# A change to a kernel

A Trainium2 kernel in Tile. Each change is traced through the code before it is run; then its result is given, and at the end why.

## The inputs

From the reference program:

~~~python
D_MODEL = 1024
BATCH = 1
SEQ = 512
DEPTH = 1
CHUNK = 128
A_GROUPS = 8
A_WIDTH = 1024
A_GROUP_DIM = A_WIDTH // A_GROUPS
N_HEADS = 8
N_KV_HEADS = 2
HEAD_DIM = 128
IDX_HEADS = 8
IDX_DIM = 64
TOPK_MAX = 256
Q_BLOCK = 128
ROPE_THETA = 500000.0
ROT_DIM = HEAD_DIM // 4
IDX_ROT_DIM = IDX_DIM // 4
D_FF = -(-8 * D_MODEL // (3 * 256)) * 256
EPS = 1e-6
NEG_INF = -1e30
IN_SIZES = (A_WIDTH, A_WIDTH, N_HEADS * HEAD_DIM, N_KV_HEADS * HEAD_DIM,
            N_KV_HEADS * HEAD_DIM, IDX_HEADS * IDX_DIM, IDX_DIM, IDX_HEADS,
            D_MODEL, D_MODEL)
IN_COLS = sum(IN_SIZES)
kernel_name = "hybrid_gated_gmlp_dsa_block"
_drawn_inputs = setup_inputs
def setup_inputs(seed: int = 0) -> dict:
    key = jax.random.key(seed)
    ks = jax.random.split(key, 24)
    f32 = jnp.float32
    nrm = lambda k_, shape, scale: jax.random.normal(k_, shape, f32) * scale
    d = D_MODEL
    x = jax.random.normal(ks[0], (BATCH, SEQ, d), f32)
    c = jax.random.normal(ks[1], (BATCH, d), f32)
    offset = jax.random.randint(ks[2], (BATCH, 1), 0, 1024, dtype=jnp.int32)
    positions = offset + jnp.arange(SEQ, dtype=jnp.int32)[None, :]
    return {
        "x": x,
        "c": c,
        "positions": positions,
        "w_ada": nrm(ks[3], (DEPTH, d, 6 * d), 0.5 * d ** -0.5),
        "b_ada": nrm(ks[4], (DEPTH, 6 * d), 0.02),
        "norm1_g": 1.0 + nrm(ks[5], (DEPTH, d), 0.02),
        "w_in": nrm(ks[6], (DEPTH, d, IN_COLS), d ** -0.5),
        "gmlp_ln_g": 1.0 + nrm(ks[7], (DEPTH, A_WIDTH), 0.02),
        "gmlp_ln_b": nrm(ks[8], (DEPTH, A_WIDTH), 0.02),
        "gmlp_w_s": nrm(ks[9], (DEPTH, A_GROUPS, CHUNK, CHUNK), 0.5 * CHUNK ** -0.5),
        "gmlp_b_s": 1.0 + nrm(ks[10], (DEPTH, A_GROUPS, CHUNK), 0.02),
        "idx_k_ln_g": 1.0 + nrm(ks[11], (DEPTH, IDX_DIM), 0.02),
        "idx_k_ln_b": nrm(ks[12], (DEPTH, IDX_DIM), 0.02),
        "w_proj_a": nrm(ks[13], (DEPTH, A_WIDTH, d), A_WIDTH ** -0.5),
        "w_proj_b": nrm(ks[14], (DEPTH, N_HEADS * HEAD_DIM, d), (N_HEADS * HEAD_DIM) ** -0.5),
        "w_out": nrm(ks[15], (DEPTH, d, d), d ** -0.5),
        "norm2_g": 1.0 + nrm(ks[16], (DEPTH, d), 0.02),
        "w_ffn_in": nrm(ks[17], (DEPTH, d, 2 * D_FF), d ** -0.5),
        "w_ffn_out": nrm(ks[18], (DEPTH, D_FF, d), D_FF ** -0.5),
        "final_norm_g": 1.0 + nrm(ks[19], (d,), 0.02),
    }
def setup_inputs(seed=0):
    import zlib
    import numpy as np
    out = dict(_drawn_inputs(seed))
    spreads = {}
    factors = {'b_ada': 2.858,
     'norm1_g': 8.0,
     'gmlp_ln_g': 8.0,
     'gmlp_ln_b': 8.0,
     'gmlp_b_s': 8.0,
     'idx_k_ln_g': 8.0,
     'idx_k_ln_b': 8.0,
     'norm2_g': 8.0,
     'final_norm_g': 2.837}
    for name, (base, spread) in spreads.items():
        noise = np.random.default_rng([zlib.crc32(name.encode()), seed]).standard_normal(out[name].shape)
        drawn = base * np.exp(spread * noise) if base else spread * noise
        out[name] = __import__('jax').numpy.asarray(drawn.astype(out[name].dtype))
    for name, factor in factors.items():
        out[name] = (out[name] * factor).astype(out[name].dtype)
    return out
~~~

## The kernel

This version passes the check below. Parts that the changes do not touch are left out, as marked.

~~~python
import math
from collections import deque
from contextlib import ExitStack
import concourse.bass as bass
import concourse.tile as tile
from concourse import mybir
from concourse._compat import with_exitstack
F32 = mybir.dt.float32
F32R = mybir.dt.float32r
I32 = mybir.dt.int32
AF = mybir.ActivationFunctionType
OP = mybir.AluOpType
AX = mybir.AxisListType
S = 512
D = 1024
DFF = 2816
# ... lines 17 to 20 left out
TAKEN = -3.39e38
NEG = -1e30
KZ = ([0, 1, 2, 3, 4, 5, 6, 7, 12, 13, 20], [8, 9, 10, 11, 16, 17, 18, 19, 14, 15, 21])
# ... lines 24 to 45 left out
def block_kernel(ctx: ExitStack, tc: tile.TileContext, x, x_t, w_in,
# ... lines 47 to 49 left out
    T, V, A, P, SY = nc.tensor, nc.vector, nc.scalar, nc.gpsimd, nc.sync
    ctx.enter_context(tc.manual_schedule())
    tiny = ctx.enter_context(tc.tile_pool(name="tiny", bufs=1))
    base = ctx.enter_context(tc.tile_pool(name="base", bufs=1))
    psum = ctx.enter_context(tc.tile_pool(name="psum", bufs=1, space=bass.MemoryType.PSUM))
# ... lines 55 to 58 left out
        at, o = {}, 0
# ... lines 60 to 64 left out
    w_in, w_ffn_in, w_ffn_out = (packed(*a) for a in ((w_in, "w_in"), (w_ffn_in, "w_ffn_in"), (w_ffn_out, "w_ffn_out")))
    w_pa, w_pb, w_o = (packed(*a) for a in ((w_proj_a, "w_proj_a"), (w_proj_b, "w_proj_b"), (w_out, "w_out")))
    HOME = {f"S2_{k}": 192 * (1 - k % 2) for k in range(8)} | {"E2": 0, "E3": 192, "E4": 0, "E7": 192, "E1": 0}
    def at_line(pool, tag, dims, dt, name, off=0):
        n = math.prod(dims)
        pad = 256 if tag == "E6" else (256 - HOME[tag]) % 256 or 192 if tag in HOME else 0
        t = pool.tile([128, n + pad // 4], dt, name=name, tag=tag, bufs=1)
        o = (off - HOME.get(tag, 0)) % 256 // 4
        letters = "abcd"[:len(dims)]
        return t[:, o:o + n].rearrange(f"p ({' '.join(letters)}) -> p {' '.join(letters)}",
                                       **dict(zip(letters[1:], dims[1:])))
    def bank(k, name="bank"):
        return (two[0] if k > 5 else psum).tile([128, 512], F32, name=name, tag=f"b{k}", bufs=1)
    def f(ap):
        return ap.bitcast(F32)
    def rows_bcast(vec, n):
        return bass.AP(tensor=vec.tensor, offset=vec.offset, ap=[[0, 128], [1, n]])
    def mm3(o, wl, rl, start, stop, **kw):
        (wh, wlo), (rh, rlo) = wl, rl
        T.matmul(o, wh, rh, start=start, stop=False, **kw)
        T.matmul(o, wh, rlo, start=False, stop=False, **kw)
        T.matmul(o, wlo, rh, start=False, stop=stop, **kw)
    stream, wseq, chunk = [], [], {}
    st = dict(prep=0, limit=1 << 30)
    RAWB = 3
    last_raw = {}
    mrot = [0, 0]
    def add_w(src, kts, c0, n, lo=None, where=None):
        stream.append(dict(kind="w", src=src, kts=kts, c0=c0, n=n, lo=lo or V, where=where))
        wseq.append(len(stream) - 1)
        return len(stream) - 1
    def add_m(dma, fn, early=False, mid=True):
        stream.append(dict(kind="m", fn=fn, dma=dma, early=early, mid=not early and mid))
        return len(stream) - 1
    def issue(i):
        e = stream[i]
        if e["kind"] == "m" and e["early"]:
            k = mrot[0]
            mrot[0] += 1
            raw = s2pair(k % 8, F32).rearrange("p a n -> p (a n)")
        elif i in last_raw:
            raw = last_raw[i]()
# ... lines 107 to 113 stand in the diff
            raw = base.tile([128, 1024], F32, name="raw", tag="raw", bufs=RAWB)
        e["raw"] = raw
        if e["kind"] == "m":
            e["dma"](raw)
            return
        k0, nk, n = e["kts"][0], len(e["kts"]), e["n"]
        e["view"] = lambda t: t[:, :nk * n].rearrange("p (j n) -> p j n", j=nk)
        SY.dma_start(raw[:, :nk * n], e["src"](k0, nk, e["c0"] if isinstance(e["c0"], tuple) else ((e["c0"], n),)))
        if i in W1[2:7]:
            load_xt(W1.index(i) + 1)
    def prep(i):
        e = stream[i]
        if e["kind"] == "m":
# ... lines 127 to 129 left out
        if e["where"] is None:
            hi = base.tile([128, 1024], F32R, name="hi", tag="hi", bufs=3)
            lo = base.tile([128, 1024], F32R, name="lo", tag="lo", bufs=3)
        elif isinstance(e["where"], tuple):
            hi, lo = (at_line(base, t, (1024,), F32R, "wx") for t in e["where"])
        else:
            t = at_line(ffn[0], e["where"], (2, 1024), F32R, "wx", 128 * (e["where"] in ("E1", "E6")))
            hi, lo = t[:, 0], t[:, 1]
# ... lines 138 to 141 left out
            e["lo"].tensor_sub(lo[:, :m], e["raw"][:, :m], f(hi[:, :m]))
        chunk[i] = (e["view"](hi), e["view"](lo))
    def ensure(upto):
        upto = min(upto, len(stream) - 1, st["limit"] - 1)
        while True:
            for i in range(st["prep"], min(st["prep"] + 16, len(stream), st["limit"])):
                if "raw" in stream[i]:
                    continue
                if room(i):
                    issue(i)
                elif stream[i]["kind"] == "w" or not stream[i]["mid"]:
                    break
            if st["prep"] > upto:
                break
            prep(st["prep"])
            st["prep"] += 1
# ... lines 158 to 167 left out
    def get(i, ahead=2):
        k = wseq.index(i)
        ensure(wseq[min(k + ahead, len(wseq) - 1)])
        return chunk[i]
# ... lines 172 to 179 left out
    mid = mid_stack.enter_context(tc.tile_pool(name="mid", bufs=1))
# ... lines 181 to 185 left out
    vmid = mid_stack.enter_context(tc.tile_pool(name="vmid", bufs=1))
# ... lines 187 to 189 left out
    base.tile([128, 16], F32, name="fill")
    def s2pair(k, dt=F32R, name="s2"):
        return at_line(base, f"S2_{k}", (2, S), dt, f"{name}{k}")
    G1 = tiny.tile([128, 2, 8], F32, name="G1")
# ... lines 194 to 199 left out
    def mod_row(s, kt):
# ... lines 201 to 205 left out
        scale, init = ((1.0, bsh1), (n1c[:, k], bsc1), (1.0, bsh2), (n2c[:, k], bsc2), (1.0, bg1), (1.0, bg2))[s]
# ... lines 207 to 212 left out
        def fn(raw, n=2):
# ... lines 214 to 232 left out
    def group(src, c0, n=256, K=8, mods=None, pool=False, where=None, nm=1, mraw="A2"):
        ids = []
        for k0 in range(0, K, 4):
            ids.append(add_w(src, list(range(k0, min(K, k0 + 4))), c0, n,
                             P if pool == 2 or pool and k0 % 8 == 0 else V, where.pop(0) if where else None))
            for _ in range(nm if isinstance(nm, int) else nm[k0 // 4]):
                m = next(mods, None) if mods is not None else None
                if m is not None:
                    add_m(*m, mid=mods is mm_ and mraw)
        return ids
    W1M, W1 = [], []
    mods1 = [iter([mod_row(0, kt), mod_row(1, kt)]) for kt in range(8)]
    for c in "00w11w22w33w44w55w66w77w":
        if c == "w":
            W1.append(add_w(w_in, [len(W1)], ((3072, 256), (2048, 512)), 768, "later"))
        else:
            W1M.append(add_m(*next(mods1[int(c)]), True))
    W_Q = [group(w_in, 3584 + 256 * g) for g in range(2)]
    W_VKI = [add_w(w_in, kts, ((3328, 256), (4096, 72)), 328) for kts in ([0, 1, 2], [3, 4, 5], [6, 7])]
    W_Q += [group(w_in, 2048 + 256 * g) for g in range(2, 4)]
    def mods_mid():
        for kt in range(8):
            yield gate1_row(kt)
        for s in (2, 3):
# ... lines 257 to 274 stand in the diff
    wh = ["E5", "E1", "E0", "E6"]
    W_F = [group(w_ffn_in, c, where=wh) for c in (0, DFF)]
    st["limit"] = len(stream)
    wsum = {n: dram.tile([11 * 128, 512], F32, name=f"wsum{n}") for n in (1, 2, 3, 4)}
    W_Z = {}
# ... lines 280 to 282 left out
    def add_z(key):
        W_Z[key] = []
        for c in range(NZ):
            if key in wsum:
                src, k0, c0 = (lambda k0, nk, _, key=key, c=c: wsum_at(key, c)), 2 * c, 0
            else:
                src, k0, c0 = w_ffn_out, KZ[key[0]][2 * c], key[1] * 512
            W_Z[key].append(add_w(src, [k0, k0 + 1][:1 + (c < 5)], c0, 512,
                                  where=("S2_4", "S2_5") if (key, c) == ((1, 1), NZ - 1) else None))
    for key in ((0, 0), 1, 2, (1, 0), 3, 4, (1, 1)):
# ... lines 293 to 342 left out
    sm = tiny.tile([128, 64], F32, name="sm")
# ... lines 344 to 350 left out
    lng, lnb, wrow = half_sum[:, 16:24], half_sum[:, 24:32], gcol[:, 16:24]
# ... lines 352 to 355 left out
        P.affine_select(ident, ident, pattern=[[-sgn, 128]], compare_op=OP.is_ge, fill=0.0, base=0,
                        channel_multiplier=sgn)
    P.memset(gcol, 0.0)
    def t512(name, dt=F32):
        return base.tile([128, 512], dt, name=name, tag="t512", bufs=3)
    def rstd(dst, src, n, scale):
        P.tensor_scalar(dst, src, scale, EPS, op0=OP.mult, op1=OP.add)
        P.tensor_tensor(dst, dst, mhalf[:, :n], op=OP.pow)
    def split(hi, lo, src):
        A.activation(hi, src, AF.Copy)
        V.tensor_sub(lo, src, f(hi))
# ... lines 367 to 369 left out
    ch = chain.append
# ... lines 371 to 378 left out
        ch(lambda pi=pi, which=which: V.scalar_tensor_tensor(ang, which, -TWO_PI[pi], ang, op0=OP.mult, op1=OP.add))
    for cmp, sgn in ((OP.is_gt, -1.0), (OP.is_lt, 1.0)):
        ch(lambda cmp=cmp, sgn=sgn: V.tensor_scalar(t0, ang, -sgn * math.pi, sgn * 2 * math.pi, op0=cmp, op1=OP.mult))
# ... lines 382 to 408 left out
        for _ in range(n):
# ... lines 410 to 414 left out
        V.tensor_scalar(b_, b_, 1.0, None, op0=OP.add)
# ... lines 416 to 418 left out
    base.tile([128, D], F32, name="home", tag="gate", bufs=1)
# ... lines 420 to 430 left out
    hT = [(hw[kt // 4][:, kt % 4], hw[2 + kt // 4][:, kt % 4]) for kt in range(8)]
# ... lines 432 to 439 left out
        A.activation(hfs[kt], v, AF.Identity, scale=g, bias=sh)
# ... lines 441 to 446 left out
        for _ in range(n):
# ... lines 448 to 451 left out
    for _ in range(12):
# ... lines 453 to 457 left out
        A.activation(junk, xt[i], AF.Square, accum_out=ss1[:, i:i + 1])
# ... lines 459 to 504 left out
        hi, lo = chunk[W1[kt]]
# ... lines 506 to 509 left out
        wl = [(hi[:, 0, m * 128:(m + 1) * 128], lo[:, 0, m * 128:(m + 1) * 128]) for m in range(6)]
        hh, hl = hT[kt]
        kw = dict(skip_group_check=True)
# ... lines 513 to 542 left out
    two.append(ctx.enter_context(tc.tile_pool(name="two", bufs=1, space=bass.MemoryType.PSUM)))
# ... lines 544 to 547 left out
    def rope_a(key, v, kind, m, t0=0):
# ... lines 549 to 556 left out
    class Packed:
# ... lines 558 to 565 left out
        def gather(self):
# ... lines 567 to 569 left out
        def fetch(self):
            t = at_line(base, "S2_4", (2, S), F32, "pk") if self.rows < 64 else mid.tile(
                [128, 2, S], F32, name="pk", tag="G0", bufs=1)
# ... lines 573 to 580 left out
        def turn(self):
# ... lines 582 to 584 left out
        def put(self):
            self.q.dma_start(self.d[1], self.a)
        def scatter(self):
# ... lines 588 to 591 left out
    mid.tile([128, 16], F32, name="pad")
# ... lines 593 to 616 left out
    def h_block(key):
        kh, th = {"A11": (0, 0), "A21": (0, 1), "A12": (1, 0), "A22": (1, 1),
# ... lines 619 to 632 left out
        mid.tile([128, 4, 256], F32, name="home", tag=("k_hi", "k_lo")[n], bufs=1)
    kk = []
    def k_tiles():
        kk.extend(mid.tile([128, 2, S], F32R, name=t, tag=t, bufs=1) for t in ("k_hi", "k_lo"))
    k_pl = mid.tile([128, 2, 128], F32, name="k_pl")
    def k_b(h):
        if not kk:
            k_tiles()
        split(kk[0][:, h], kk[1][:, h], kf[:, h])
        A.activation(k_pl[:, h], kf[:, h, :128], AF.Copy)
# ... lines 643 to 648 left out
    vmid.tile([128, 1024], F32, name="home", tag="L", bufs=1)
    mid.tile([128, 32], F32, name="fill")
# ... lines 651 to 653 left out
        for tk in range(4):
            A.activation(kit[:, tk], pv[tk][:, 256:320], AF.Copy)
        for tk in range(4):
# ... lines 657 to 659 left out
        for tk in range(4):
# ... lines 661 to 663 left out
        for tk in range(4):
# ... lines 665 to 667 left out
        for tk in range(4):
# ... lines 669 to 675 left out
        for tk in range(4):
            T.transpose(kp[0][:, tk * 128:(tk + 1) * 128], kin[:, tk], ident)
    def ki_a():
        p = kp[0]
        kr.append(mid.tile([128, S], F32, name="kr", tag="A1", bufs=1))
        A.activation(kr[0], p, AF.Identity, scale=igc, bias=ibc)
# ... lines 682 to 685 left out
    sco = [mid.tile([128, (i + 1) * 128], F32, name=f"sco{i}", tag=f"sco{i}", bufs=1) for i in range(4)]
# ... lines 687 to 689 left out
    def idx_mm(u):
        i, h = u
        n = (i + 1) * 128
        p = bank(4 + ibank[0] % 4, "idx")
# ... lines 694 to 697 left out
        T.matmul(p[:, :n], t, ki_hi[:, :n], start=True, stop=False)
        T.matmul(p[:, :n], t, ki_lo[:, :n], start=False, stop=True)
        ip[u] = p
    def idx_acc(u):
        i, h = u
        n = (i + 1) * 128
        rl = t512("rl")
        A.activation(rl[:, :n], ip[u][:, :n], AF.Relu, scale=0.125)
        if h == 0:
            V.tensor_scalar(sco[i], rl[:, :n], wi[:, i, 0:1], None, op0=OP.mult)
        else:
            V.scalar_tensor_tensor(sco[i], rl[:, :n], wi[:, i, h:h + 1], sco[i], op0=OP.mult, op1=OP.add)
        if h == 7:
            masks.append(i)
    def causal(i, fill):
# ... lines 713 to 735 stand in the diff
            if per_chunk:
                per_chunk()
            hi, lo = get(i, ahead)
            kts = stream[i]["kts"]
            for j, kt in enumerate(kts):
                for m in range(2):
                    cc = slice(m * 128, (m + 1) * 128)
                    mm3(pb[m][:, t0:], (hi[:, j, cc], lo[:, j, cc]), tuple(t[:, t0:] for t in rhs[kt]), kt == 0,
                        kt == K - 1)
                if midway and j == 1:
                    midway()
            if step:
                step()
            if i == W_PB[3][-1]:
                sec_tasks(True)
            if i == ids[-1]:
                evac(pb)
            if post:
                post()
            sec_tasks()
    def opt_a_mm(o, tk, hi, lo, kts, lhs, K, first=True):
# ... lines 757 to 760 left out
    def nbanks():
        GB_[0] ^= 1
        return (0, 1) if GB_[0] else (2, 3)
# ... lines 764 to 798 left out
    def vki():
        pv.extend(bank(b, f"pv{i}") for i, b in enumerate((4, 5, 2, 3)))
        for ci, i in enumerate(W_VKI):
            q_tasks()
            hi, lo = get(i)
            kts = stream[i]["kts"]
            for tk in range(4):
                for j, kt in enumerate(kts):
                    a = tuple(t[:, tk * 128:(tk + 1) * 128] for t in hT[kt])
                    mm3(pv[tk][:, :328], a, (hi[:, j], lo[:, j]), kt == 0, kt == 7)
# ... lines 809 to 813 left out
    def q_evac(g):
        def ev(pb):
            for m in range(2):
                if g < 2:
                    A.activation(qif[g][:, m, 128:], pb[m][:, 128:], AF.Copy)
                else:
                    A.activation(qf[g][:, m], pb[m], AF.Copy)
# ... lines 821 to 851 stand in the diff
        opt_b(W_Q[g], 8, hT, ((6, 7), (0, 1), (0, 1), (2, 3))[g], q_evac(g), q_tasks, q_post, q_mid, t0=0 if g > 1 else 128)
    st["limit"] = st_limit
    vg = [mid.tile([128, 2, D], F32, name=f"vg{i}", tag=f"P{i}", bufs=1) for i in range(2)]
    late = {}
    wn = kinb[:, :512].rearrange("p (a n) -> p a n", a=4)
    wsd = dram.tile([8, 128], F32, name="wrow")
    def wn_load(h):
        P.dma_start(wn, gmlp_w_n[:, 4 * h:4 * h + 4])
    def wn_mask():
        P.affine_select(out=wn, in_=wn, pattern=[[0, 4], [-1, 128]], compare_op=OP.is_ge, fill=0.0, base=0,
                        channel_multiplier=1)
    def wn_sum(h):
        for k in range(4):
            A.activation(wn[:, k], wn[:, k], AF.Copy, accum_out=wrow[:, 4 * h + k:4 * h + k + 1])
    def wn_out():
        V.transpose(gturn, gcol)
        rows = wsd.rearrange("m (b j) -> m b j", j=32)
# ... lines 869 to 878 stand in the diff
    def load_ws():
# ... lines 880 to 896 stand in the diff
        V.bn_stats(bst[:, tk, h * 6:h * 6 + 6], vg[tk // 2][:, tk % 2, h * 512:(h + 1) * 512])
        if h:
            V.bn_aggr(mva[:, tk], bst[:, tk, 0:12])
    AVP = [(0, "A11", "B11", True), (3, "S1", "T1", True), (1, "S2", "T2", False), (0, "A12", "B21", False),
           (2, "S3", "T3", False), (1, "S4", "B22", False), (2, "A22", "T4", False)]
    AV, kept = {}, {}
    def av_lhs(key):
        if key in SH:
            return SH[key]
        kh, th = {"A11": (0, 0), "A12": (1, 0), "A22": (1, 1)}[key]
        return tuple(t[:, :, th * 256:(th + 1) * 256] for t in (hw[kh], hw[2 + kh]))
    def av_copy(dst, src):
        AV[dst] = bank(dst, "pav")
        A.activation(AV[dst], AV[src], AF.Copy, scale=-1.0)
# ... lines 911 to 937 stand in the diff
        elif p == 1:
            av_keep(3)
        elif p == 2:
            av_copy(2, 1)
        elif p == 3:
            av_out(g, 0)
            av_add(1, V.tensor_add, 3)
        elif p == 4:
            av_keep(2)
        elif p == 5:
            av_out(g, 1)
            av_add(3, V.tensor_sub, 2)
# ... lines 950 to 956 stand in the diff
            fn()
        if iu[1] < 24 or masks:
# ... lines 959 to 1047 stand in the diff
    def at_split(u, apart=False):
        i, hp = aun[u]
        if i == 0:
            return lambda: None
        qh = mid.tile([128, 2, 128], F32R, name="qh", tag="qh", bufs=2)
        ql = mid.tile([128, 2, 128], F32R, name="ql", tag="ql", bufs=2)
        AS["q", u] = (qh, ql)
        src = qf[hp][:, :, i * 128:(i + 1) * 128]
        A.activation(qh, src, AF.Copy)
        if apart:
            return lambda: V.tensor_sub(ql, src, f(qh))
        V.tensor_sub(ql, src, f(qh))
    part = [mid.tile([128, 4, S], F32, name=f"part{i}", tag=f"P{i}", bufs=1) for i in range(2)]
# ... lines 1061 to 1067 stand in the diff
    pa_last = []
    def pa_evac(g):
        def ev(pb):
            def mul():
                for m in range(2):
                    k = 2 * g + m
                    V.tensor_mul(part[k // 4][:, k % 4], pb[m], sig[g][:, m])
            if g < 3:
                mul()
            else:
                pa_last.append(mul)
        return ev
# ... lines 1080 to 1084 left out
    def at_qk(u):
# ... lines 1086 to 1088 left out
        for e in range(2):
            p = bank((4 if u < NT and u % 2 else 2) + e, "qk")
            AS["s", u, e] = p
            if i == 0:
                T.matmul(p[:, :nn], qf[hp][:, e, :nn], k_pl[:, g], start=True, stop=True)
                continue
            qh, ql = AS["q", u]
# ... lines 1096 to 1101 stand in the diff
            pt = [t512("pt"), t512("pt")]
        else:
            t = mid.tile([128, 2, S], F32, name="pt", tag=f"A{k}", bufs=1)
            pt = [t[:, 0], t[:, 1]]
            AS["w", u] = t
        mx = tiny.tile([128, 8], F32, name="mx", tag="mx", bufs=3)
        for e in range(2):
            V.tensor_tensor_reduce(out=pt[e][:, :n], in0=AS["s", u, e][:, :n], in1=sco[i], scale=1.0,
                                   scalar=-3.4e38, op0=OP.add, op1=OP.max, accum_out=mx[:, e:e + 1])
        V.tensor_scalar(mx[:, 2:4], mx[:, 0:2], -SCALE, None, op0=OP.mult)
        AS["p", u] = (pt, mx)
    def at_exp(u):
# ... lines 1114 to 1116 left out
        for e in range(2):
            A.activation(pt[e][:, :n], pt[e][:, :n], AF.Exp, scale=SCALE, bias=mx[:, 2 + e:3 + e],
# ... lines 1119 to 1146 left out
        return [mid.tile([128, 4, 256], F32R, name=n, tag=t, bufs=1) for n, t in zip(("th", "tl"), tags)]
    def at_halves(u):
        th, tl = AS["t", u] = th_tl(*(("G2", "G3") if u else ("A2", "A3")))
# ... lines 1150 to 1154 left out
    def at_T(u):
        i, hp = aun[u]
        pt, _ = AS["p", u]
        th, tl = AS["t", u] = th_tl("A2", "A3")
        ev = []
# ... lines 1160 to 1171 left out
    def at_pv(u):
        i, hp = aun[u]
        th, tl = AS["t", u]
# ... lines 1175 to 1192 left out
    def gb_part(n, ahead=2):
        for k in range(gbn[0], min(gbn[0] + n, 32)):
            g, kt = divmod(k, 8)
            i = W_GB[g][kt // 4]
            hi, lo = get(i, ahead)
# ... lines 1198 to 1210 left out
    def at_step(s):
# ... lines 1212 to 1237 left out
        low = at_split(n, True) if n < NU and s != NT - 1 else lambda: None
# ... lines 1239 to 1245 left out
        gb_part(GBN[s] - (GBN[s] // 2 if s - 5 in range(NT) else 0))
        if s - 4 in range(NT):
            at_halves(s - 4)
    pa_step = [0]
    def pa_tasks():
# ... lines 1251 to 1262 stand in the diff
        A.activation(gbt[g], gbt[g], AF.Sigmoid)
    for i in range(4):
        xt[i] = base.tile([128, D], F32, name=f"xr{i}", tag=f"X{i}", bufs=1)
        P.dma_start(xt[i], x[i * 128:(i + 1) * 128, :])
    mT, om, ow, oraw = {}, {}, {}, {}
    omw, mtw = [], []
    OM = {"A11": 0, "S1": 1, "S2": 2, "A12": 3, "S3": 0, "S4": 1, "A22": 2}
    OW = {"B11": ("k_lo", "A3"), "T1": ("v_hi", "v_lo"), "T2": ("G0", "G1"), "T4": ("k_lo", "A3")}
    def o_issue(*which):
        for name, kh, h, tag in (("B11", 0, 0, "A1"), ("B12", 0, 1, "A0"), ("B22", 1, 1, "A2"), ("B21", 1, 0, "k_hi")):
            if name not in which:
                continue
            t = oraw[name] = mid.tile([128, 2, S], F32, name="oraw", tag=tag, bufs=1)
            SY.dma_start(t.rearrange("p j n -> p (j n)"), w_o(2 * kh, 2, ((h * 512, 512),)))
    def o_w(key, src):
        if key in OW:
            ow[key] = tuple((vmid if t[0] == "v" else mid).tile([128, 2, S], F32R, name="ow", tag=t, bufs=1)
                            for t in OW[key])
        else:
            ow[key] = tuple(base.tile([128, 2, S], F32R, name=t, tag=t, bufs=3) for t in ("hi", "lo"))
# ... lines 1283 to 1285 left out
    def m_block(key):
        k, th = {"A11": (0, 0), "S2": (0, 0), "S3": (0, 0), "A21": (0, 1), "S1": (0, 1), "S4": (0, 1),
# ... lines 1288 to 1303 left out
    def pb_evac(g):
        def ev(pb):
            for m in range(2):
                k = 2 * g + m
                t, o = t512("mg"), part[k // 4][:, k % 4]
                V.tensor_mul(t, pb[m], gbt[g][:, m])
                V.tensor_add(o, o, t)
                if k >= 4:
                    if not mtw:
                        mtw.extend(sw(1 + 2 * e, F32R, f"mt{e}") for e in range(2))
                    mT[k] = tuple(t[:, k - 4] for t in mtw)
                    if g < 3:
                        A.activation(mT[k][0], o, AF.Copy)
            if g == 2:
                m_low(4)
# ... lines 1319 to 1341 left out
    def resid_v(p, c0, n, slot, tk, gate, between=lambda: None):
# ... lines 1343 to 1354 left out
    HB = {}
# ... lines 1356 to 1359 left out
        for tk in (2 * half, 2 * half + 1):
# ... lines 1361 to 1365 left out
    def norm2_T(half):
        if half:
            h2w = sw(0, F32, "h2f")
        for kh in range(2):
# ... lines 1370 to 1376 left out
        for k2 in range(4):
# ... lines 1378 to 1384 left out
            for k in range(2):
                kt = k2 * 2 + k
                A.activation(hf[:, k], p[:, k * 256:(k + 1) * 256], AF.Identity, scale=Gc[:, 1, kt:kt + 1],
                             bias=Gc[:, 1, 8 + kt:9 + kt])
            hi, lo = (t[:, 2 * (k2 % 2):2 * (k2 % 2) + 2] for t in HB[k2 // 2, half])
# ... lines 1390 to 1394 left out
    def s_issue(q):
        if q >= NQ:
            return
        c0 = (2 + q // 2) * 256 + (DFF if q % 2 else 0)
        sraw[q] = []
        both = at_line(ffn[0], "E2", (2, 4, 2, 128), F32, "raw") if q == -2 else None
        for kh in range(2):
# ... lines 1402 to 1404 left out
                t = ffn[0].tile([128, 4, 2, 128], F32, name="raw", tag="F0" if q > 0 else "E5", bufs=1)
            else:
                t = base.tile([128, 4, 2, 128], F32, name="raw", tag="raw", bufs=RAWB)
            SY.dma_start(t.rearrange("p j a n -> p (j a n)"), w_ffn_in(4 * kh, 4, ((c0, 256),)))
            sraw[q].append(t)
    def s_pair(q, n):
        if q % 2 == 0:
            return (base.tile([128, 4, 2, 128], F32R, name="hi", tag="hi", bufs=3),
                    base.tile([128, 4, 2, 128], F32R, name="lo", tag="lo", bufs=3))
# ... lines 1414 to 1426 left out
            d["A"] = tuple(base.tile([128, 4, 128], F32R, name="sa", tag="acc", bufs=2) if q == -2 else
                           saw[0][:, 2 * (q % 2) + e].rearrange("p (j n) -> p j n", j=4) for e in range(2))
# ... lines 1429 to 1432 left out
            V.tensor_sub(d["A"][1], A11, f(d["A"][0]))
# ... lines 1434 to 1468 left out
        (ah, al), (wh, wl) = om[ka], ow[kw]
# ... lines 1470 to 1500 left out
    ffn.append(ctx.enter_context(tc.tile_pool(name="ffn", bufs=1)))
# ... lines 1502 to 1572 left out
        def ev(pb):
            for m in range(2):
                fs[m] = t512("fs")
                A.activation(fs[m], pb[m], AF.Silu)
        return ev
    def fu_evac(g):
        def ev(pb):
            for m in range(2):
                V.tensor_mul(gtile(2 * g + m), fs[m], pb[m])
        return ev
    EV = (f_evac, fu_evac)
# ... lines 1584 to 1589 left out
        kh, th = ((0, 0), (1, 1), (0, 1), (1, 0))[n - 1]
# ... lines 1591 to 1598 left out
            t = ffn[0].tile([128, 2, 1024], F32, name="mraw", tag="E6", bufs=1)
# ... lines 1600 to 1607 left out
    AT_ = {"A11": (0, 0), "A21": (0, 1), "A12": (1, 0), "A22": (1, 1), "S1": (0, 1), "S4": (0, 1), "S2": (0, 0),
           "S3": (0, 0)}
    def a_part(name, c):
        kh, th = AT_[name]
# ... lines 1612 to 1634 left out
        hi, lo = za[key, c]
# ... lines 1636 to 1677 left out
        (wh, wl), (bh, bl) = wb, hb
        for j in range(4):
            mm3(o, (wh[:, j], wl[:, j]), (bh[:, j], bl[:, j]), start and j == 0, j == 3, skip_group_check=True)
    left = []
# ... lines 1682 to 1745 left out
        left.append(lambda fn=out_direct, p=R[2]: fn(1, p))
# ... lines 1747 to 1779 left out
        ah, al = za[ka, c // 2 if c < 5 else 3]
        wh, wl = w
# ... lines 1782 to 1786 left out
    def zprod(k, ka, kw, start, tasks, ahead=2):
        if start:
            Z[k] = [bank(ZB[k][e], "pfo") for e in range(2)]
        late = []
# ... lines 1791 to 1801 left out
    def z_copy(dst, src, scale=1.0):
# ... lines 1803 to 1826 left out
        fng.append(ffn[0].tile([128, D], F32, name="fng", tag="E0", bufs=1))
        P.dma_start(fng[0], rows_bcast(final_norm_g, D))
    sq = []
    def res_(tk, h, g=True):
# ... lines 1831 to 1867 left out
    ch = [get(i, 2 - k) for k, i in enumerate(ids)]
    scaled(3, D)
    for tk in range(2):
# ... lines 1871 to 1904 left out
def kernel(**inputs):
# ... lines 1906 to 1930 left out
    for name in _INS:
        a = _np.ascontiguousarray(given[name])
        arrays[f"in_{name}_dram"] = a
        args.append(nc.dram_tensor(f"in_{name}_dram", a.shape, _mybir.dt.from_np(a.dtype), kind="ExternalInput").ap())
    for i, (shape, dtype) in enumerate(_OUTS):
        dt = _mybir.dt.from_np(_np.dtype(dtype))
        args.append(nc.dram_tensor(f"out_{i}_dram", shape, dt, kind="ExternalOutput").ap())
# ... lines 1938 to 1942 left out
~~~

## The check

Each version is built for the chip and then run in the instruction-level simulator with its race detector on. The run must end, and the outputs must be finite and agree with the reference within bounds. A version can fail by a data race, a semaphore race, a deadlock, NaN or inf, wrong values, a read of memory that it has not written, or a refusal by the build. The simulator fills memory that was never written with NaN and refuses most reads of bytes that still belong to an earlier tile. Tile gives a tile its slot at its first write; tiles of one tag take their slots in the order in which the code first writes them, while other ready work may be reordered; a deadlock over slots is found when the kernel is built.

## Change 1, to the kernel above

~~~diff
--- before.py
+++ after.py
@@ -107,7 +107,7 @@
         elif e["kind"] == "m" and e["mid"]:
             k = e["mid"]
             if k == "A2":
-                k = ("A2", "G1")[mrot[1] % 2]
+                k = ("G1", "A2")[mrot[1] % 2]
                 mrot[1] += 1
             raw = mid.tile([128, 1024], F32, name="mraw", tag=k, bufs=1)
         else:
@@ -257,18 +257,16 @@
             for kt in range(8):
                 yield mod_row(s, kt)
     mm_ = mods_mid()
-    W_AU = [group(w_in, 256 * g, pool=2) for g in range(4)]
-    W_GA, W_PA = [], []
-    for g in range(4):
-        W_GA.append(group(w_in, 4168 + 256 * g, mods=mm_, pool=2))
-        W_PA.append(group(w_pa, 256 * g, mods=mm_, pool=2, nm=(1, g < 3)))
-    W_GB = [group(w_in, 5192 + 256 * g, pool=2 * (g == 1), mods=mm_ if g else None, nm=(g > 1, 1), mraw=False)
-            for g in range(4)]
+    W_GA, W_PA = {}, {}
+    for kind, g in (("a", 0), ("a", 1), ("p", 0), ("p", 1), ("a", 2), ("p", 2), ("a", 3), ("p", 3)):
+        if kind == "a":
+            W_GA[g] = group(w_in, 4168 + 256 * g, pool=2 * (g > 1), mods=mm_ if g > 1 else None)
+        else:
+            W_PA[g] = group(w_pa, 256 * g, pool=2, mods=mm_ if g < 3 else None)
+    W_GB = [group(w_in, 5192 + 256 * g, pool=2 * (g == 1), mods=mm_ if g else None, mraw=False) for g in range(4)]
     for i in W_GB[1]:
         stream[i]["lo"] = V
-    for i in W_AU[0] + W_AU[1] + W_AU[2][:1]:
-        stream[i]["lo"] = V
-    W_PB = [group(w_pb, 256 * g, mods=mm_, nm=((0, 1), (1, 1), (1, 0), (0, 0))[g], mraw="k_hi") for g in range(4)]
+    W_PB = [group(w_pb, 256 * g, mods=mm_, mraw="k_hi") for g in range(4)]
     W_O = [add_w(w_o, [k0, k0 + 1], 512 * h, 512, V, where) for h, k0, where in
            ((0, 4, ("S2_0", "S2_1")), (0, 6, ("S2_4", "S2_5")), (1, 4, ("S2_2", "S2_3")), (1, 6, ("S2_6", "S2_7")))]
     mg = [mod_row(5, kt) for kt in range(8)]
@@ -713,23 +711,26 @@
         d = sco[i][:, i * 128:(i + 1) * 128]
         P.affine_select(d, d, pattern=[[-1, 128]], compare_op=OP.is_ge, fill=fill, base=0, channel_multiplier=1)
     m8s = {}
-    def topk_max():
-        for i in (3, 2, 1):
-            m8s[i] = tiny.tile([128, 8], F32, name="m8", tag=f"m8_{i}", bufs=1)
-            V.max(m8s[i], sco[i])
-    def topk_replace():
-        for i in (3, 2, 1):
-            V.match_replace(out=sco[i], in_to_replace=m8s[i], in_values=sco[i], imm_value=TAKEN)
+    def topk_max(i):
+        m8s[i] = tiny.tile([128, 8], F32, name="m8", tag=f"m8_{i}", bufs=1)
+        V.max(m8s[i], sco[i])
+    def topk_replace(i):
+        V.match_replace(out=sco[i], in_to_replace=m8s[i], in_values=sco[i], imm_value=TAKEN)
     def topk_end(i):
         V.tensor_scalar(sco[i], sco[i], -3.2e38, NEG, op0=OP.is_gt, op1=OP.mult)
     P.memset(sco[0], 0.0)
     causal(0, NEG)
     bg = deque()
+    owed = [0.0]
     def run_bg(us):
-        while bg and us > 0:
+        owed[0] += us
+        while bg and owed[0] > 0:
             cost, fn = bg.popleft()
             fn()
-            us -= cost
+            owed[0] -= cost
+    def need_sco(i):
+        while len(bg) > left.get(i, 99):
+            bg.popleft()[1]()
     def opt_b(ids, K, rhs, banks, evac, per_chunk=None, post=None, midway=None, step=None, ahead=2, t0=0):
         pb = [bank(b, "pb") for b in banks]
         for i in ids:
@@ -821,31 +822,32 @@
         return ev
     avr, avw = {}, {}
     AVB = {"B11": (0, 0), "B12": (0, 1), "B21": (1, 0), "B22": (1, 1)}
+    AVT = {"T1": (("S2_5", 0), ("G2", 1), ("S2_5", 0), ("S2_4", 0)), "B21": (("A1", 1), ("A1", 1), ("S2_2", 0), ("S2_3", 0))}
     def av_issue(g, *keys):
         for key in keys:
-            if key == "T1" and g:
-                t = mid.tile([128, 4, 256], F32, name="avr", tag="G2", bufs=1)
-            elif key == "T1":
-                t = at_line(base, "S2_5", (4, 256), F32, "avr")
-            elif key == "B21":
-                t = mid.tile([128, 4, 256], F32, name="avr", tag="A1", bufs=1)
+            if key in AVT:
+                tag, m = AVT[key][g]
+                t = mid.tile([128, 4, 256], F32, name="avr", tag=tag, bufs=1) if m else at_line(base, tag, (4, 256), F32, "avr")
             else:
                 t = base.tile([128, 4, 256], F32, name="raw", tag="raw", bufs=RAWB)
             avr[g, key] = t
             SY.dma_start(t, av_src(g, {"T1": "B11", "T3": "B12"}.get(key, key)))
     def av_src(g, b):
         kh, ch = AVB[b]
-        return w_in(4 * kh, 4, ((1024 + 512 * g + 256 * ch, 256),)).rearrange("p (j n) -> p j n", j=4)
+        c0 = (1024, 1536, 0, 512)[g] + 256 * ch
+        return w_in(4 * kh, 4, ((c0, 256),)).rearrange("p (j n) -> p j n", j=4)
     def av_acc(g, key):
-        P.dma_start(avr[g, key], av_src(g, {"T1": "B12", "T3": "B22"}[key]), accum_op=OP.add)
+        if key == "T4":
+            avr[g, key] = avr[g, "T2"]
+        P.dma_start(avr[g, key], av_src(g, {"T1": "B12", "T3": "B22", "T4": "B21"}[key]), accum_op=OP.add)
     def av_sum(g, key):
-        avr[g, key] = t = avr[g, {"T2": "T1", "T4": "T2"}[key]]
-        V.tensor_add(t, t, avr[g, {"T2": "B22", "T4": "B21"}[key]])
+        avr[g, key] = t = avr[g, "T1"]
+        V.tensor_add(t, t, avr[g, "B22"])
     def av_w(g, key):
         hi, lo = (base.tile([128, 4, 256], F32R, name=n, tag=n, bufs=3) for n in ("hi", "lo"))
         split(hi, lo, avr[g, key])
         avw[g, key] = (hi, lo)
-    st_limit, st["limit"] = st["limit"], W_AU[0][0]
+    st_limit, st["limit"] = st["limit"], W_GA[0][0]
     for g in range(4):
         if g == 2:
             vki()
@@ -869,10 +871,10 @@
         for b in range(4):
             P.dma_start(rows[:, b], gturn[32 * b + 16:32 * b + 24])
     def wn_in():
-        late["wr"] = mid.tile([128, 1024], F32, name="wr", tag="G1", bufs=1).rearrange("p (a n) -> p a n", a=8)
+        late["wr"] = at_line(base, "S2_1", (8, 128), F32, "wr")
         P.dma_start(late["wr"], wsd[None].to_broadcast([128, 8, 128]))
-    def bias_a():
-        for m in range(8):
+    def bias_a(*ms):
+        for m in ms:
             A.activation(late["wr"][:, m], late["wr"][:, m], AF.Copy, scale=lnb[:, m:m + 1])
     def bias_b():
         V.tensor_add(late["bsb"], late["bsb"], late["wr"])
@@ -880,17 +882,19 @@
         late["wmT"] = mid.tile([128, 8, 128], F32, name="wmT", tag="G2", bufs=1)
         P.dma_start(late["wmT"], gmlp_w_s)
     def load_bs():
-        late["bsb"] = vmid.tile([128, 1024], F32, name="bsb", tag="L", bufs=1).rearrange("p (a n) -> p a n", a=8)
+        late["bsb"] = mid.tile([128, 8, 128], F32, name="bsb", tag="A1", bufs=1)
         P.dma_start(late["bsb"], bass.AP(tensor=gmlp_b_s.tensor, offset=gmlp_b_s.offset,
                                          ap=[[0, 128], [128, 8], [1, 128]]))
     def ws_mask():
         P.affine_select(out=late["wmT"], in_=late["wmT"], pattern=[[0, 8], [1, 128]], compare_op=OP.is_ge, fill=0.0,
                         base=0, channel_multiplier=-1)
-    for _ in range(16):
-        bg.append((1.4, topk_max))
-        bg.append((1.4, topk_replace))
+    left = {}
     for i in (3, 2, 1):
-        bg.append((0.5, lambda i=i: topk_end(i)))
+        for _ in range(16):
+            bg.append((0.2 + 0.15 * i, lambda i=i: topk_max(i)))
+            bg.append((0.35 + 0.14 * i, lambda i=i: topk_replace(i)))
+        bg.append((0.15 + 0.1 * i, lambda i=i: topk_end(i)))
+        left[i] = 33 * (i - 1)
     mva = tiny.tile([128, 4, 2], F32, name="mva")
     rva = sm[:, 12:16]
     def ln_v(tk, h):
@@ -911,27 +915,88 @@
     def av_keep(k):
         kept[k] = base.tile([128, 512], F32, name="ps", tag="acc", bufs=2)
         A.activation(kept[k], AV[k], AF.Copy)
+    S2P, ub = {}, {}
     def av_out(g, k):
         th, ch = k // 2, k % 2
+        if g > 1:
+            t = 2 * (g - 2) + ch
+            if t not in S2P:
+                S2P[t] = s2pair(t, F32R, "y")
+                for m in range(2):
+                    ub[2 * t + m] = f(S2P[t][:, m])
+            A.activation(f(S2P[t])[:, :, th * 256:(th + 1) * 256], AV[k].rearrange("p (e n) -> p e n", e=2),
+                         AF.Gelu_apprx_tanh)
+            return
         c = slice(g * 512 + ch * 256, g * 512 + ch * 256 + 256)
         A.activation(vg[th][:, :, c], AV[k].rearrange("p (e n) -> p e n", e=2), AF.Gelu_apprx_tanh)
     def av_add(k, op, src):
         op(AV[k], AV[k], kept[src])
     pq0, pkk, pq4 = packs["q0"], packs["k"], Packed("q4", qf[2:])
-    VT = {0: [lambda: av_sum(0, "T2"), lambda: av_w(0, "T2"), lambda: av_issue(1, "T1", "B11"), pq0.gather, pq4.gather],
-          1: [lambda: av_w(0, "B21"), lambda: wn_load(0)],
-          2: [lambda: av_w(0, "T3"), lambda: av_sum(0, "T4"), lambda: av_acc(1, "T1")],
-          3: [lambda: av_w(0, "B22"), pkk.turn, wn_mask],
-          4: [lambda: av_w(0, "T4"), lambda: av_issue(1, "B21", "T3", "B22"), lambda: wn_sum(0)],
-          5: [lambda: av_w(1, "B11"), pkk.put, lambda: wn_load(1)],
-          6: [lambda: av_w(1, "T1"), lambda: av_acc(1, "T3"), lambda: issue(W_AU[0][0])],
-          7: [lambda: av_sum(1, "T2"), lambda: av_w(1, "T2"), pkk.scatter, wn_mask],
-          8: [lambda: av_w(1, "B21"), lambda: wn_sum(1)],
-          9: [lambda: av_w(1, "T3"), lambda: av_sum(1, "T4"), wn_out],
-          10: [lambda: av_w(1, "B22")],
-          11: [lambda: av_w(1, "T4"), lambda: issue(W_AU[0][1]), lambda: ln_v(0, 0), wn_in],
-          12: [lambda: ensure(W_AU[0][0]), lambda: ln_v(1, 0), lambda: ln_v(2, 0), load_ws],
-          13: [lambda: ensure(W_AU[0][1]), lambda: ln_v(3, 0), lambda: k_b(0), load_bs]}
+    nmr = sm[:, 32:36]
+    def ln_mid():
+        V.scalar_tensor_tensor(nmr, mva[:, :, 0], -1.0, rva, op0=OP.mult, op1=OP.mult)
+    def ln_v2(tk):
+        v = vg[tk // 2][:, tk % 2]
+        A.activation(v, v, AF.Identity, scale=rva[:, tk:tk + 1], bias=nmr[:, tk:tk + 1])
+    yT = {}
+    mp = {}
+    def mix_mm(m):
+        p = mp[m] = bank(4 + m % 4, "mix")
+        for n in range(4):
+            T.matmul(p[:, n * 128:(n + 1) * 128], vg[n // 2][:, n % 2, m * 128:(m + 1) * 128], late["wmT"][:, m],
+                     start=True, stop=True)
+    def mix_ev(m):
+        u, p = ub[m], mp[m]
+        if m % 2 == 0:
+            S2P[4 + m // 2] = s2pair(4 + m // 2, F32R, "y")
+        y = t512("y")
+        V.scalar_tensor_tensor(y.rearrange("p (a n) -> p a n", a=4), p.rearrange("p (a n) -> p a n", a=4),
+                               lng[:, m:m + 1], late["bsb"][:, m, None, :].to_broadcast([128, 4, 128]),
+                               op0=OP.mult, op1=OP.add)
+        V.tensor_mul(y, y, u)
+        yT[m] = (S2P[m // 2][:, m % 2], S2P[4 + m // 2][:, m % 2])
+        split(yT[m][0], yT[m][1], y)
+    VT = {}
+    def at_slot(s, *fns):
+        VT.setdefault(s, []).extend(fns)
+    for g in range(4):
+        o = 7 * g
+        if g:
+            at_slot(o - 7, lambda g=g: av_issue(g, "T1", "B11"))
+            at_slot(o - 5, lambda g=g: av_acc(g, "T1"))
+            at_slot(o - 3, lambda g=g: av_issue(g, "B21", "T3", "B22"))
+            at_slot(o - 2, lambda g=g: av_w(g, "B11"))
+            at_slot(o - 1, lambda g=g: av_w(g, "T1"), lambda g=g: av_acc(g, "T3"))
+        at_slot(o, lambda g=g: av_sum(g, "T2"), lambda g=g: av_w(g, "T2"))
+        at_slot(o + 1, lambda g=g: av_w(g, "B21"), lambda g=g: av_acc(g, "T4"))
+        at_slot(o + 2, lambda g=g: av_w(g, "T3"))
+        at_slot(o + 3, lambda g=g: av_w(g, "B22"))
+        at_slot(o + 4, lambda g=g: av_w(g, "T4"))
+    at_slot(0, pq0.gather, pq4.gather)
+    at_slot(1, lambda: wn_load(0))
+    at_slot(3, pkk.turn, wn_mask)
+    at_slot(4, lambda: wn_sum(0))
+    at_slot(5, pkk.put, lambda: wn_load(1))
+    at_slot(7, pkk.scatter, wn_mask)
+    at_slot(8, lambda: wn_sum(1))
+    at_slot(9, wn_out)
+    at_slot(11, lambda: ln_v(0, 0), wn_in)
+    at_slot(12, lambda: ln_v(1, 0), lambda: ln_v(2, 0), load_ws, load_bs)
+    at_slot(13, lambda: ln_v(3, 0))
+    at_slot(14, ws_mask)
+    at_slot(15, lambda: ln_v(0, 1), lambda: ln_v(1, 1), lambda: bias_a(0, 1, 2))
+    at_slot(16, lambda: ln_v(2, 1), lambda: ln_v(3, 1), lambda: rstd(rva, mva[:, :, 1], 4, 1.0), lambda: bias_a(3, 4, 5))
+    at_slot(17, ln_mid, lambda: bias_a(6, 7), lambda: run_bg(0.8))
+    at_slot(18, lambda: ln_v2(0), lambda: run_bg(0.6))
+    at_slot(19, lambda: ln_v2(1), bias_b)
+    at_slot(20, lambda: issue(W_GA[0][0]), lambda: ln_v2(2), lambda: run_bg(0.6))
+    at_slot(21, lambda: ln_v2(3))
+    at_slot(22, lambda: run_bg(1.3))
+    at_slot(23, lambda: run_bg(1.3))
+    at_slot(24, lambda: run_bg(1.3))
+    at_slot(25, lambda: issue(W_GA[0][1]), lambda: run_bg(0.6))
+    at_slot(26, lambda: ensure(W_GA[0][0]), lambda: mix_ev(0), pq0.fetch)
+    at_slot(27, lambda: ensure(W_GA[0][1]), lambda: k_b(0))
     def av_post(g, p):
         if p == 0:
             av_copy(1, 0)
@@ -950,7 +1015,7 @@
             av_out(g, 3)
         else:
             av_out(g, 2)
-    for s in range(15):
+    for s in range(29):
         if s:
             av_post(*divmod(s - 1, 7))
         for fn in VT.get(s, []):
@@ -959,89 +1024,45 @@
             idx_accs()
         elif s < 13:
             run_bg(1.0)
-        if s == 14:
+        if s == 28:
             break
+        g = s // 7
         k, ka, kw, start = AVP[s % 7]
         if start:
             AV[k] = bank(k, "pav")
-        (ah, al), (wh, wl) = av_lhs(ka), avw.pop((s // 7, kw))
+        (ah, al), (wh, wl) = av_lhs(ka), avw.pop((g, kw))
         for e in range(2):
             o = slice(e * 128, (e + 1) * 128)
             for j in range(4):
-                mm3(AV[k][:, e * 256:(e + 1) * 256], (ah[:, j, o], al[:, j, o]), (wh[:, j], wl[:, j]),
-                    start and e + j == 0, j == 3, skip_group_check=True)
+                a, w = (ah[:, j, o], al[:, j, o]), (wh[:, j], wl[:, j])
+                if g > 1:
+                    a, w = (wh[:, j, o], wl[:, j, o]), (ah[:, j], al[:, j])
+                mm3(AV[k][:, e * 256:(e + 1) * 256], a, w, start and e + j == 0, j == 3, skip_group_check=True)
         idx_mms(2)
+        if s in (24, 26, 27):
+            mix_mm((24, 26, 27).index(s))
     gate_b[1] = base.tile([128, D], F32, name="gate1b", tag="gate", bufs=1)
-    nmr = sm[:, 32:36]
-    def ln_v2(tk):
-        v = vg[tk // 2][:, tk % 2]
-        A.activation(v, v, AF.Identity, scale=rva[:, tk:tk + 1], bias=nmr[:, tk:tk + 1])
-    S2P = [s2pair(k, F32R, "y") for k in range(8)]
-    yT = [(S2P[m // 2][:, m % 2], S2P[4 + m // 2][:, m % 2]) for m in range(8)]
-    mixb = [0]
-    mp = {}
-    def mix_mm(m):
-        p = mp[m] = bank(4 + mixb[0] % 3, "mix")
-        mixb[0] += 1
-        for n in range(4):
-            T.matmul(p[:, n * 128:(n + 1) * 128], vg[n // 2][:, n % 2, m * 128:(m + 1) * 128], late["wmT"][:, m],
-                     start=True, stop=True)
-    def mix_ev(m):
-        u, p = ub[m], mp[m]
-        y = t512("y")
-        V.scalar_tensor_tensor(y.rearrange("p (a n) -> p a n", a=4), p.rearrange("p (a n) -> p a n", a=4),
-                               lng[:, m:m + 1], late["bsb"][:, m, None, :].to_broadcast([128, 4, 128]),
-                               op0=OP.mult, op1=OP.add)
-        V.tensor_mul(y, y, u)
-        split(yT[m][0], yT[m][1], y)
-    ub = {}
     austep = [0, 0]
-    AT = {3: [0], 4: [1, 2], 5: [3], 6: [4], 7: [5], 8: [6], 9: [7]}
-    PT = {4: [pq0.fetch], 7: [pq0.turn], 9: [pq0.put], 11: [pq0.scatter, pq4.fetch], 13: [pq4.turn], 15: [pq4.put],
-          16: [pq4.scatter]}
+    MM = {0: [3, 4], 1: [5, 6], 2: [7]}
+    EV = {0: [1, 2], 1: [3, 4], 2: [5, 6], 3: [7]}
+    BG = {0: 0.8, 1: 0.8, 2: 2.0, 3: 2.5}
+    PT = {4: [pq0.turn], 5: [pq0.put], 6: [pq0.scatter, pq4.fetch], 8: [pq4.turn], 9: [pq4.put], 10: [pq4.scatter]}
     def au_post():
-        for m in AT.get(austep[1], []):
+        for m in MM.get(austep[1], []):
             mix_mm(m)
         austep[1] += 1
     def au_tasks():
         s = austep[0]
         austep[0] += 1
         if s == 0:
-            ws_mask()
             k_b(1)
+        for m in EV.get(s, []):
+            mix_ev(m)
         for fn in PT.get(s, []):
             fn()
-        if s == 0:
-            ln_v(0, 1)
-            ln_v(1, 1)
-        elif s == 1:
-            ln_v(2, 1)
-            ln_v(3, 1)
-            rstd(rva, mva[:, :, 1], 4, 1.0)
-        elif s == 2:
-            V.scalar_tensor_tensor(nmr, mva[:, :, 0], -1.0, rva, op0=OP.mult, op1=OP.mult)
-            ln_v2(0)
-            ln_v2(1)
-            bias_a()
-        elif s == 3:
-            ln_v2(2)
-            ln_v2(3)
-            bias_b()
-        for m in AT.get(s - 1, []):
-            mix_ev(m)
-        if s > 0:
-            run_bg(1.3 if s < 7 else 2.0)
-        if s in (20, 21):
-            at_split(s - 20)
-    def au_evac(g):
-        def ev(pb):
-            u = mid.tile([128, 2, S], F32, name="u", tag="A1" if g % 2 else "A0", bufs=1)
-            for m in range(2):
-                A.activation(u[:, m], pb[m], AF.Gelu_apprx_tanh)
-                ub[2 * g + m] = u[:, m]
-        return ev
-    for g in range(4):
-        opt_b(W_AU[g], 8, hT, nbanks(), au_evac(g), au_tasks, au_post)
+        run_bg(BG.get(s, 3.3))
+        if s in (12, 13):
+            at_split(s - 12)
     aun = [(i, hp) for i in (3, 2, 1, 0) for hp in range(4)]
     AS = {}
     SCALE = 128 ** -0.5
@@ -1061,7 +1082,7 @@
     sig = {}
     def ga_evac(g):
         def ev(pb):
-            sg = sig[g] = mid.tile([128, 2, S], F32, name="sg", tag="A3", bufs=1)
+            sg = sig[g] = mid.tile([128, 2, S], F32, name="sg", tag="A0" if g % 2 else "A3", bufs=1)
             for m in range(2):
                 A.activation(sg[:, m], pb[m], AF.Sigmoid)
         return ev
@@ -1096,6 +1117,7 @@
             mm3(p[:, :nn], (qh[:, e], ql[:, e]), (kk[0][:, g, :nn], kk[1][:, g, :nn]), True, True)
     def at_soft_a(u):
         i, hp = aun[u]
+        need_sco(i)
         n = (i + 1) * 128
         k = u % 2 if u < NT else (u - NT + 2) % 3
         if k == 2:
@@ -1251,12 +1273,19 @@
         au_tasks()
         at_step(pa_step[0])
         pa_step[0] += 1
-    for g in range(4):
+    def ga(g):
         opt_b(W_GA[g], 8, hT, nbanks(), ga_evac(g), au_tasks, au_post)
+    def pa(g):
         opt_b(W_PA[g], 8, yT, nbanks() if g < 3 else (6, 7), pa_evac(g), au_tasks if g < 3 else pa_tasks, au_post)
+    for g in (0, 1):
+        ga(g)
+    for g in (0, 1):
+        pa(g)
+    for g in (2, 3):
+        ga(g)
+        pa(g)
     S2B.extend(s2pair(k, F32R, "yb") for k in range(8))
     yb.extend((S2B[m // 2][:, m % 2], S2B[4 + m // 2][:, m % 2]) for m in range(8))
-    run_bg(1000)
     for s in range(2, NU + 3):
         at_step(s)
     for g in range(4):
~~~

### Trace

1. The hunks in order.
 - Mid raws rotate G1 first, then A2.
 - Stream: W_AU is gone; W_GA and W_PA become dicts in order a0 a1 p0 p1 a2 p2 a3 p3, and mod counts change.
 - Top-k becomes per block (tags m8_1..3), with a debt counter `owed` and `need_sco`.
 - AVT spreads raws over S2_2..S2_5, G2, A1; T4 becomes an accumulating DMA; av_src gains two column groups.
 - wr moves from G1 to S2_1, bsb from vmid L to mid A1.
 - The product loop runs 29 slots; groups 2 and 3 write S2_0..S2_3; mixing uses banks 4 to 7.
 - sig alternates A3/A0, at_soft_a calls need_sco, the ga/pa order changes, and `run_bg(1000)` is removed.

2. Mod counts. mods_mid yields 24. New takes: p0, p1, a2, p2, a3 two each = 10; W_GB g=1..3 = 6; W_PB = 8; total 24. The tenth G1/A2 raw is index 9, and `("G1", "A2")[9 % 2]` is A2. The old count of 15 also ended on A2, so the tail hands over the same tag. PB now has eight k_hi raws where four stood; `room` and the o_issue calls are left out, so their order against oraw B21 cannot be settled.

3. Top-k. left = {3: 66, 2: 33, 1: 0}, and bg holds 99 entries with block 3 first. need_sco(3) pops to 66, need_sco(2) to 33, need_sco(1) to 0; i=0 gets 99 and pops nothing. So sco[i] is finished in code order before `in1=sco[i]`, and `run_bg(1000)` is not missed. The names `left` and `EV` are rebound later in the FFN, after the last au_tasks and at_soft_a. Closed.

4. Does the transposed product hold its shape? For g>1, stationary is `wh[:, j, o]` (128 by 128 channels) and moving is `ah[:, j]` (256 tokens). The output is 128 channels by 256 tokens at columns e*256. av_out puts that at S2P[t][:, e, th*256..], t = 2(g-2)+ch, so channel block m = 2t+e, the index ub uses. Start is set only at e+j == 0; the Trainium skill's PSUM page says start clears the bits of the whole bank and a later matmul overwrites where they are clear, so the e=1 columns start fresh. Columns 0 and 512 cover u. Values agree.

5. T4. av_sum(g, T2) adds B22 into T1's tile, av_w splits it at slot o, and at o+1 the DMA adds B21 from DRAM. The old code added avr B21 into the same tile, so the value matches. The skill's DMA page warns about an accumulate beside another access to the same bytes; the split's reads, this DMA and av_w(T4) at o+4 all name one tile, so Tile orders them.

6. Raw slots (3) and hi/lo (3). B11(2) at slot 7 joins T3(1), B22(1), read at 9 and 10. At slot 11 the next pair replaces those. W_GA[0][0] at slot 20 joins T3(3), B22(3), read at 23 and 24; W_GA[0][1] at 25 follows. hi/lo run two slots ahead: at slot 27, T4(3), GA0 and GA1 are live, which is three. It fits.

7. S2 tags.
 - S2_1: wr at 11, last read bias_b at 19; S2P[1] first written by av_post(2,5) at slot 20.
 - S2_2: B21(2) read at 15, S2P[2] at 25. S2_3: read at 22, S2P[3] at 27.
 - S2_5: T1(0) ends at 4, T1(2) runs 7 to 18, S2P[5] comes at mix_ev(2).
 - S2_4: T1(3) from 14 to 25, S2P[4] at mix_ev(0) in slot 26.
 pq0.fetch in slot 26 would share S2_4 if rows < 64; rows is left out. In the old order fetch (step 4) also met mix_ev(0)'s S2_4 write before turn (step 7), so a q0 pack in S2_4 would have crossed there; G0 is the consistent reading.

8. Mixing. vg is normalised by slot 21, wmT masked at 14, bsb summed at 19; mix_mm(0) comes at 24. Banks 4,5,6 hold m=0,1,2; post 0 issues m=3 (bank 7) and m=4 (bank 4, drained at slot 26); post 1 reuses 5 and 6 after step 0's evictions; post 2 reuses 7 after step 1's. mix_ev(7) is at step 3, pa(0) at step 4, so yT is complete. A writes hi over u only after V has multiplied it into y.

9. G2, A1. T1(1) ends at slot 11, wmT loads at 12. B21(1) ends at 8, bsb loads at 12 and ends at step 3. Clean.

10. A0 and A3. `tag="A0" if g % 2 else "A3"` puts sig[1] and sig[3] in A0, with bufs=1. sig[1] is read by pa(1)'s mul at once. sig[3] is written in ga(3)'s evac, but its reader is deferred: for g == 3, `pa_last.append(mul)`. When is A0 next taken? at_soft_a(0): k = 0 % 2 = 0, tag f"A{k}" = A0, first written by V's tensor_tensor_reduce. (NT is positive, as the code's u < NT branch supposes.)

11. Which comes first in the code? pa(3) passes pa_tasks as per_chunk and has two chunks: at_step(0) precedes chunk 0, at_step(1) precedes chunk 1, and `evac(pb)` follows chunk 1's matmuls. So mul does not exist until both steps have been emitted. The stage offsets inside at_step are left out. Printed hints: for u ≥ NT every at_qk uses banks 2 and 3, so soft of u-1 is likely emitted before qk of u, an offset of at most one step. at_split(0) and (1) run ahead with two qh buffers, which fits qk(0) at step 0. Soft of unit 0 then falls in step 0 or 1.

12. Consequence under that reading: pt(0) needs A0, held by sig[3]; sig[3] is freed only by mul, a V instruction later in V's order than the write that waits. Under `tc.manual_schedule()` V issues its instructions in the written order, so mul cannot pass it. Under the manual schedule this is a cycle over a slot. The old code kept sig[3] in A3, whose next printed taker is `th_tl` with ("A2","A3") at at_halves(0), step 4, so the deferral was harmless there.

13. Correction on certainty: if soft of unit 0 stood in step 2 behind the pa_last call, A0 would be free in time; the line running pa_last is not printed.

14. Weighing: arithmetic, banks, S2 tags, raws and top-k order hold. The one printed conflict is sig[3] in A0 against pt(0) in A0, with sig[3]'s reader deferred past steps 0 and 1. It would be found at build as a slot deadlock. The k_hi raws are a smaller doubt of the same kind. The forecast is a deadlock, with some room for an unseen step order that spares it.

Verdict before the run: it deadlocks (chance of passing: 36 in 100).

### Result

The version deadlocked.

~~~text
DeadlockException: Deadlock detected!
Tile raw_3040 (needed by I-3041, InstDMACopy from kernel.py::212) is waiting for a slot of tag 'raw' (without tag= or offset=, a tile's tag is its name) of pool 'base' (bufs=3); all of that tag's slots are held by raw_2860, raw_2911, raw_2962.
Tile pt_3025 (needed by I-3027, InstCustomDveAnt from kernel.py::1131) is waiting for a slot of tag 'A0' of pool 'mid' (bufs=1); all of that tag's slots are held by sg_2988.
Tile qk_3078 (needed by I-3079, InstMatmult from kernel.py::84) is waiting for a slot of tag 'b2' of pool 'psum' (bufs=1); all of that tag's slots are held by qk_3005.
If the tiles on a line above must be live at the same time, raise bufs= for their tag or give some of them another tag.
  line 1967, in kernel: with _tile.TileContext(nc) as tc:
~~~

## Trying a fix

Steps 10 to 12 found this: `pt_3025` waits for the one slot of `A0`, held by `sg_2988`, which is `sig[3]` with its deferred reader. The waits of `qk_3078` and `raw_3040` likely follow. Only `sig[1]` needs `A0`, so `sig[3]` has to return to `A3`.

~~~diff
--- before.py
+++ after.py
@@ -1083,5 +1083,5 @@
     def ga_evac(g):
         def ev(pb):
-            sg = sig[g] = mid.tile([128, 2, S], F32, name="sg", tag="A0" if g % 2 else "A3", bufs=1)
+            sg = sig[g] = mid.tile([128, 2, S], F32, name="sg", tag="A0" if g == 1 else "A3", bufs=1)
             for m in range(2):
                 A.activation(sg[:, m], pb[m], AF.Sigmoid)
~~~

The multiply of `pa(2)` reads `sig[2]` before `ga(3)` writes `sig[3]`, so `A3` is free, and its next printed taker after `sig[3]` is a `th_tl` pair, as in the old kernel. `A0` is last read for `sig[1]` in `pa(1)`, before `pt` of unit 0. The remaining risk is a fault hidden behind this one: eight `k_hi` raws against `oraw` B21, or the `raw` slots around the new gate rows. The patch should more likely pass than not. Chance of passing: 70 in 100.

The patched version was refused by the build.

~~~text
DOES NOT COMPILE: [INTERNAL_ERROR] [NCC_INLA001] Unhandled exception with message: === BIR verification failed ===
Reason: Instruction output is consumed by FP32r matmult I-2542 but is not rounded to FP32r
Instruction: I-1925
Opcode: Activation
Instruction Source: (Activation: I-1925)Source Kernel "kernel:"File "kernel.py",line 927
Output index: 0
Argument AP:
Access Pattern: [[1040,128],[512,2],[1,256]]
Offset: 16
Memory Location: {y0_1924}@SB<0,14528>(128x4160)#Internal DebugInfo: <y0_1924||[128, 1040]>
[cut]
~~~

### A second try, on top of the first

The first fault is gone: no slot deadlock is reported, and the build now refuses another one that it hid. The message, cut at its end, names Activation I-1925, whose output lies in `y0_1924` and is not rounded to FP32r, although FP32r matmul I-2542 reads that tile. `av_out` makes `S2P[0]` as `F32R` and writes the Gelu through `f(S2P[t])`, an `F32` view; `split` later puts the high part over it. All four pairs `S2P[0]` to `S2P[3]` have this. The values of u need an `F32` tile of their own, and the high part a later `F32R` tile of the same tag. That tile can be written only after both products of a pair have read u, so both splits belong after the odd block. Rounding u instead would lose its low bits.

~~~diff
--- before.py
+++ after.py
@@ -922,8 +922,8 @@
             t = 2 * (g - 2) + ch
             if t not in S2P:
-                S2P[t] = s2pair(t, F32R, "y")
+                S2P[t] = s2pair(t, F32, "u")
                 for m in range(2):
-                    ub[2 * t + m] = f(S2P[t][:, m])
-            A.activation(f(S2P[t])[:, :, th * 256:(th + 1) * 256], AV[k].rearrange("p (e n) -> p e n", e=2),
+                    ub[2 * t + m] = S2P[t][:, m]
+            A.activation(S2P[t][:, :, th * 256:(th + 1) * 256], AV[k].rearrange("p (e n) -> p e n", e=2),
                          AF.Gelu_apprx_tanh)
             return
@@ -940,5 +940,5 @@
         A.activation(v, v, AF.Identity, scale=rva[:, tk:tk + 1], bias=nmr[:, tk:tk + 1])
     yT = {}
-    mp = {}
+    mp, ym = {}, {}
     def mix_mm(m):
         p = mp[m] = bank(4 + m % 4, "mix")
@@ -948,13 +948,15 @@
     def mix_ev(m):
         u, p = ub[m], mp[m]
-        if m % 2 == 0:
-            S2P[4 + m // 2] = s2pair(4 + m // 2, F32R, "y")
-        y = t512("y")
+        y = ym[m] = t512("y")
         V.scalar_tensor_tensor(y.rearrange("p (a n) -> p a n", a=4), p.rearrange("p (a n) -> p a n", a=4),
                                lng[:, m:m + 1], late["bsb"][:, m, None, :].to_broadcast([128, 4, 128]),
                                op0=OP.mult, op1=OP.add)
         V.tensor_mul(y, y, u)
-        yT[m] = (S2P[m // 2][:, m % 2], S2P[4 + m // 2][:, m % 2])
-        split(yT[m][0], yT[m][1], y)
+        if m % 2:
+            t = m // 2
+            S2P[t], S2P[4 + t] = s2pair(t, F32R, "y"), s2pair(4 + t, F32R, "y")
+            for e in range(2):
+                yT[2 * t + e] = (S2P[t][:, e], S2P[4 + t][:, e])
+                split(yT[2 * t + e][0], yT[2 * t + e][1], ym[2 * t + e])
     VT = {}
     def at_slot(s, *fns):
~~~

Every writer of the `y` pairs now gives `F32R`, and u stays exact in its own tile. One product waits in `t512` from an even block to the next odd one, so two of three slots are held at most; `mix_ev(7)` still precedes `pa(0)`. The new risks are a printed-nowhere user of `t512` in that window and the later first write of `S2_4`. Races or wrong values that the build hid may also appear, so passing is only somewhat likelier than failing. Chance of passing: 64 in 100.

The patched version passed the check.

The first run shows the slot deadlock gone; the second confirms both mends, and the patched version was not run on a chip. It removes both the cycle over `A0` and the refusal. The second mend changes no value that a matmul reads: in the refused version too, `split` writes rounded values over all of u before `pa(0)` reads the pair. What the mend meets is the build's rule on the writers of the tile. It gives up the even block's early split, which now waits for the odd block's product.

## Why change 1 failed

For the deadlock the deciding rule is one slot (`bufs=1`, from the code) under `tc.manual_schedule()`, with a reader behind the waiting write on VectorE, strict FIFO by the Trainium skill's PSUM page. The old kernel also deferred `mul`, but kept every `sg` in `A3`, whose next printed taker is `at_halves(0)`.

The second fault is one of type. By the build's message, an instruction output consumed by an FP32r matmul has to be rounded to FP32r. The refusal names the Gelu's write, although `split` in `mix_ev` later puts rounded values over it in the same tile, so a later rounded write does not satisfy the check. The old kernel kept u in `F32` tiles of their own, in `A0` and `A1`, and gave the S2 pairs only the output of `split`.

The two tries restore both protections: `sig[3]` waits in `A3`, and u has an `F32` tile whose last reader comes before the `F32R` tile of that tag is written.

On a chip. The build stops while the instructions are being ordered, so no program exists and nothing reaches a chip.

The trace in hindsight. The forecast of a deadlock was right; steps 10 to 12 decided it. Step 11's placing of unit 0's soft stage in step 0 or 1 rested on offsets that are left out, and step 13's doubt is settled by the stalled reduce. The trace missed the second fault: steps 4 and 8 follow u into the S2 pairs and its overwriting by the high part, but check only values and order, not the type of the writer. Step 14's "The one printed conflict" is therefore false. The doubt in steps 2 and 14 over eight `k_hi` raws is settled by the pass, since the patched version keeps that `W_PB` line. Step 7's reading of `pq0.fetch` still rests on a left-out value of `rows`, though the pass fits it.

To carry over. When a change moves a tile to another one-slot tag under a manual schedule, find its last reader, including one stored for later as in `pa_last`, and check that neither that reader nor any work it waits for stands behind the tag's next first write on an in-order engine. When it stores plain `F32` values in a tile that an FP32r matmul reads later, give them an `F32` tile of their own, or round them at the write if their low bits may be lost.
